# A change to a kernel

A Trainium2 kernel in raw Bass. Each change is traced through the code before it is run; then its result is given, and at the end why.

## The inputs

From the reference program:

~~~python
D_MODEL = 1024
BATCH = 1
SEQ = 256
DEPTH = 2
N_A = DEPTH // 2
N_B = DEPTH - N_A
HEAD_DIM = 64
MIX_WIDTH = D_MODEL
MEM_LEN = 256
MEM_HEADS = 4
MEM_WIDTH = MEM_HEADS * HEAD_DIM
MAIN_WIDTH = MIX_WIDTH - MEM_WIDTH
POOL_WINDOWS = (2, 4, 8, 16)
POOL_GROUPS = len(POOL_WINDOWS)
POOL_GROUP_DIM = MAIN_WIDTH // POOL_GROUPS
SWA_Q_HEADS = MAIN_WIDTH // HEAD_DIM
SWA_KV_HEADS = 4
SWA_GROUP = SWA_Q_HEADS // SWA_KV_HEADS
KV_WIDTH = 2 * SWA_KV_HEADS * HEAD_DIM
MEM_KV_WIDTH = 2 * MEM_WIDTH
WINDOW = 128
BLOCK = 128
D_FF = 4 * D_MODEL
EPS = 1e-6
DEPTH_2 = 1
HG_HEADS = 8
HG_DK = 128
HG_DV = 128
HG_WIDTH = HG_HEADS * HG_DK
HG_CHUNK = 64
AT_HEADS = 8
AT_DH = 128
AT_WIDTH = AT_HEADS * AT_DH
MOBA_BLOCK = 256
MOBA_TOPK = 3
Q_CHUNK = 16
REL_BUCKETS = 32
REL_MAX_DIST = 128
D_FF_2 = -(-8 * D_MODEL // (3 * 256)) * 256
N_BRANCH = 2
NORM_EPS = 1e-6
IN_COLS = sum(IN_SIZES)
IN_SPLITS = [int(s) for s in np.cumsum(IN_SIZES)[:-1]]
_drawn_inputs = setup_inputs
def setup_inputs(seed=0):
    out = dict(first_inputs(seed))
    for name, value in second_inputs(seed + 1).items():
        if name != "x":
            out[name + "_2"] = value
    return out
def setup_inputs(seed=0):
    import zlib
    import numpy as np
    out = dict(_drawn_inputs(seed))
    spreads = {}
    factors = {'norm_mix': 3.695,
     'pool_scale': 3.872,
     'kv_norm': 8.0,
     'k_norm': 8.0,
     'q_norm': 8.0,
     'sinks': 5.165,
     'mem_norm': 8.0,
     'mem_q_norm': 8.0,
     'mem_k_norm': 8.0,
     'attn_norm_g_2': 7.454,
     'hg_out_norm_g_2': 8.0,
     'q_norm_g_2': 8.0,
     'k_norm_g_2': 8.0,
     'rel_bias_table_2': 8.0,
     'ffn_norm_g_2': 7.092}
    for name, (base, spread) in spreads.items():
        noise = np.random.default_rng([zlib.crc32(name.encode()), seed]).standard_normal(out[name].shape)
        drawn = base * np.exp(spread * noise) if base else spread * noise
        out[name] = __import__('jax').numpy.asarray(drawn.astype(out[name].dtype))
    for name, factor in factors.items():
        out[name] = (out[name] * factor).astype(out[name].dtype)
    return out
~~~

## The kernel

This version passes the check below. Parts that the changes do not touch are left out, as marked.

~~~python
from contextlib import ExitStack
import numpy as np
import concourse.bass as bass
from concourse import mybir
F32 = mybir.dt.float32
F32R = mybir.dt.float32r
BF16 = mybir.dt.bfloat16
I32 = mybir.dt.int32
ALU = mybir.AluOpType
ACT = mybir.ActivationFunctionType
AX_X = mybir.AxisListType.X
P = 128
SEQ = 256
TILES = SEQ // P
D = 1024
DCH = D // P
EPS = 1e-6
NEG = -1.0e30
UNIT_K = 4
NCOL = 512
UNIT = UNIT_K * NCOL
RAW_SLOTS, PART_SLOTS = 4, 3
HI_AHEAD = (PART_SLOTS - 1) * UNIT_K
AT_CHUNKS = 32
DH = 64
SWA_HEADS, KV_HEADS, MEM_HEADS = 12, 4, 4
WINDOWS = (2, 4, 8, 16)
PG = 192
D_FF, D_FF2 = 4096, 2816
H2 = 8
BUCKETS = 32
LEVELS = (1, 2, 4, 8, 16, 32, 64)
GAIN_ROWS = {}
# ... lines 34 to 39 left out
N_GAINS = _at
GEMMS = {
# ... lines 42 to 52 left out
def h_slot(c):
    return 8 + c % (AT_CHUNKS - 8)
class Plan:
    def __init__(self):
        self.steps, self.units, self.groups, self.batches = [], [], [], []
        self.count = {}
        self.group_of = {}
        self.hs_last = {}
        self.prob_batch = {}
        self.closed = {}
    def tick(self, name):
        self.count[name] = self.count.get(name, 0) + 1
        return self.count[name]
    def now(self, name):
        return self.count.get(name, 0)
    def add(self, kind, **st):
        st["kind"] = kind
        st["at"] = dict(self.count)
        self.steps.append(st)
        return st
    def mm(self, gemm, ng, kq, need=(), between=()):
        needs = need if isinstance(need, dict) else {0: need}
        kch, cols, base, how = GEMMS[gemm]
        g = self.group_of.get((gemm, ng))
        if g is None:
            n0 = ng * NCOL
            g = dict(gemm=gemm, ng=ng, n0=n0, w=min(NCOL, cols - n0), kch=kch, how=how, index=len(self.groups),
                     engine="dve" if how in ("res", "gate", "ffg", "ffu") else "act", chunks=0)
            g["free"] = {e: sum(o["engine"] == e for o in self.groups[:-1]) for e in ("act", "dve")}
            self.groups.append(g)
            self.group_of[gemm, ng] = g
        first = kq * UNIT_K
        u = dict(index=len(self.units), gemm=gemm, k0=first, kn=min(UNIT_K, kch - first), n0=g["n0"], w=g["w"],
                 c0=self.now("chunk"))
        self.units.append(u)
        g["last_unit"] = u["index"] + 1
        for k in range(u["kn"]):
            self.tick("chunk")
            self.add("mm", unit=u, group=g, k=k, need=list(needs.get(k, ())), start=g["chunks"] == 0,
                     stop=g["chunks"] == kch - 1)
            g["chunks"] += 1
            if k < len(between) and between[k]:
                between[k]()
    def evac(self, gemm, ng, **more):
        g = self.group_of[gemm, ng]
        self.add("evac", group=g, **more)
        g["done"] = self.tick("evac_" + g["engine"])
        return ("evac_" + g["engine"], g["done"])
    def batch(self, src, dst, how, need, gains=None, scale=None, head=None, more=()):
        b = dict(index=len(self.batches), src=src, dst=dst, how=how, need=need, gains=gains, scale=scale, head=head,
                 splits=[(dst, gains), *more])
        b["act"] = self.tick("t_act")
        b["dve"] = self.tick("t_dve") if how == "split" else self.now("t_dve")
        if len(self.batches) >= 2:
            o = self.batches[-2]
            b["free"] = ("t_dve", o["dve"]) if o["how"] == "split" else ("t_act", o["act"])
        self.batches.append(b)
        self.tick("t_full")
        self.add("batch", batch=b)
        return b
    def split_ready(self):
        return ("t_dve", self.now("t_dve"))
def build_plan():
    pl = Plan()
    def col_of(gain, c=0):
        return GAIN_ROWS[gain][0] + c
    def turn(src, c, dst, need, gain=None, one_gain=False, also=()):
        def cols(g):
            return None if g is None else (col_of(g),) * 2 if one_gain else (col_of(g, c), col_of(g, c + 1))
        return lambda: pl.batch([(src, c), (src, c + 1)], dst + c, "split", need, gains=cols(gain),
                                more=[(d + c, cols(g)) for d, g in also])
    def plain(src, c, dst, need, gain=None, scale=None, how="plain"):
        return lambda: pl.batch([(src, c), (src, c + 1)], dst, how, need, gains=(col_of(gain),) * 2 if gain else None,
                                scale=scale)
    def stats(name, src, need):
        pl.tick("stats")
        pl.add("stats", n=pl.now("stats"), src=src, name=name, need=need)
    def head_squares(src, heads, need, off=0):
        n = pl.tick("headnorm")
        st = dict(n=n, src=src, heads=heads, off=off, need=need)
        pl.add("head_squares", **st)
        return lambda: (pl.tick("head_scaled"), pl.add("head_scale", **st)), ("head_normed", n)
    def scores(kind, h, **more):
        hd = dict(a=pl.tick("head"), type=kind, h=h, use6=pl.tick("use6"), full6=pl.tick("full6"), **more)
        pl.add("scores", head=hd)
        return hd
    def turn_probs(hd):
        pl.add("normalise", head=hd)
        hd["batch"] = pl.batch(None, None, "probs", ("probs_ready", hd["a"]), head=hd)
        pl.prob_batch[hd["a"]] = hd["batch"]["index"] + 1
    def values(hd, chunk):
        close = hd["type"] == "moba" or hd["h"] % 2 == 1
        if hd["type"] == "moba" or not close:
            values.use7 = pl.tick("use7")
        hi7 = pl.tick("hi7") if close else 0
        pl.tick("values")
        pl.add("values", head=hd, batch=hd["batch"], use7=values.use7, close=close, chunk=chunk, hi7=hi7)
        pl.closed[chunk] = ("free7", values.use7)
    def head_steps(heads):
        live = []
        for i in range(len(heads) + 3):
            def ahead(i=i):
                if i < len(heads):
                    live.append(scores(heads[i][0], heads[i][1], layer=heads[i][3]))
                if 2 <= i < len(heads) + 2:
                    turn_probs(live[i - 2])
            def behind(i=i):
                if i < len(heads):
                    pl.add("softmax", head=live[i])
                if i >= 3:
                    values(live[i - 3], heads[i - 3][2])
            yield ahead
            yield behind
    def woven_mm(order, steps):
        steps = list(steps)
        total = sum(min(UNIT_K, GEMMS[gm][0] - kq * UNIT_K) for gm, _, kq, *_ in order)
        at = 0
        def upto(n):
            nonlocal at
            while at < n and at < len(steps):
                steps[at]()
                at += 1
        seen = 0
        for gm, ng, kq, need, *after in order:
            kn = min(UNIT_K, GEMMS[gm][0] - kq * UNIT_K)
            pl.mm(gm, ng, kq, need() if callable(need) else need,
                  between=[lambda n=seen + k + 1: upto(n * len(steps) // total) for k in range(kn)])
            seen += kn
            for step in after:
                step()
        upto(len(steps))
    def halves(ready):
        return {0: [(ready[0], ready[1] - 1)], 2: [ready]}
    def pair(gemm, need, late=(), first_x=None):
        n = -(-GEMMS[gemm][0] // UNIT_K)
        ready = None
        for kq in range(n):
            pl.mm(gemm, 0, kq, need if kq == 0 else [ready] if ready else [],
                  between=[None] + list(late) if kq == 0 else ())
            if kq == 0 and late:
                ready = pl.split_ready()
            if kq == n - 1:
                done0 = pl.evac(gemm, 0)
                turns = first_x(done0) if first_x else []
            else:
                turns = []
            pl.mm(gemm, 1, kq, between=[None] + turns)
        return pl.split_ready(), pl.evac(gemm, 1)
    evens = (0, 2, 4, 6)
    AHEAD_1, SCALE_1 = 8, 3
    pl.add("gains", use6=pl.tick("use6"))
    pl.tick("full6")
    gains = ("free6", 1)
    for c in evens:
        turn("mem", c, 16, gains, "mem0")()
    first_mem = pl.split_ready()[1]
    need = {k: [("t_dve", first_mem - 3 + k // 2)] for k in (0, 2)}
    pl.mm("mem0", 0, 0, need, between=[turn("x", c, 0, gains, "mix0") for c in evens])
    r = pl.split_ready()
    stats("mem", "mem", ("mem_in", 16))
    pl.mm("mem0", 0, 1, between=[turn("mem", c, 24, gains, "mem1") for c in evens])
    kv_done = pl.evac("mem0", 0)
    stats("x0", "x", ("x_in", 16))
    scale_k, k_normed = head_squares("mkv0", 4, kv_done)
    pl.mm("in0", 1, 0, [r], between=[None, None, scale_k])
    pl.mm("in0", 1, 1, between=[plain("mkv0", 0, ("mkt0", 0), k_normed, "mk0")])
    hi_done = pl.evac("in0", 1)
    scale_q, q_normed = head_squares("nat", 4, hi_done, off=12)
    pl.mm("in0", 0, 0, between=[None, None, scale_q, plain("nat", 6, ("qt", 6), q_normed, "mq0")])
    pool_use = {}
    def pool_diff(gi):
        pl.tick("full6")
        pool_use[gi] = pl.tick("use6")
        pl.add("pool_diff", gi=gi, use6=pool_use[gi], need=("evac_act", pl.group_of["in0", 0]["done"]),
               full6=pl.now("full6"))
    def pool_mix(gi):
        pl.tick("full7")
        pl.tick("hi7")
        pl.add("pool_mix", gi=gi, use7=pl.tick("use7"), hi7=pl.now("hi7"), full7=pl.now("full7"), diff=pool_use[gi])
        return ("free7", pl.now("use7"))
# ... lines 233 to 235 left out
    def pool_pair(gi):
        def go():
            pool_diff(gi)
            if gi:
                mixed[gi - 1] = pool_mix(gi - 1)
        return go
# ... lines 242 to 247 left out
    mix = mixed[3]
    def mlp(l, first, done1, gain, first_x):
        stats(gain, "x", done1)
        for half in (0, 1):
            up, down = f"up{l}{half}", f"down{l}{half}"
            def finish(ng):
                n = pl.tick("squares")
                pl.evac(up, ng, hs=n)
                return ng, n
            def turns(ng, n):
                def go(pr):
                    b = pl.batch([(("hs", (n - 1) % 2), pr), (("hs", (n - 1) % 2), pr + 1)],
                                 h_slot(half * 16 + ng * 4 + pr), "split", ("squared", n))
                    pl.hs_last[n] = b["index"] + 1
                return [lambda: go(0), None, lambda: go(2)]
# ... lines 263 to 291 left out
    def first_half(gain, dst=0, also=()):
        return lambda done0: [turn("x", c, dst, done0, gain, also=also) for c in (0, 2)]
# ... lines 294 to 296 left out
    pl.mm("out0", 1, 1, between=[None] + first_half("mlp0")(done0))
    first, done1 = pl.split_ready(), pl.evac("out0", 1)
    first, done1 = mlp(0, first, done1, "mlp0", first_half("kv", 16, [(0, "mix1")]))
    stats("mix1", "x", done1)
    pl.mm("kv", 0, 0, halves(first), between=[None] + [turn("x", c, 16, done1, "kv", also=[(0, "mix1")]) for c in (4, 6)])
    r = pl.split_ready()
    pl.mm("in1", 1, 0)
    pl.mm("kv", 0, 1, [r])
    kv_done = pl.evac("kv", 0)
    scale_k, k_normed = head_squares("kvn", 4, kv_done)
    dups = [plain("kdup", pr, ("kt1", pr), k_normed, "k") for pr in (0, 2)]
    pl.mm("in1", 1, 1, between=[None, None, scale_k])
    hi_done = pl.evac("in1", 1)
    scale_q, q_normed = head_squares("nat", 8, hi_done, off=8)
    pl.mm("in1", 0, 0, between=[dups[0], dups[1], None, scale_q])
    steps = list(head_steps([("mem", h, 14 + h // 2, 1) for h in range(4)] +
                            [("swa", h, 8 + h // 2, 1) for h in (8, 9, 10, 11, *range(8))]))
    low = {}
    def low_squares():
        low["scale"], low["normed"] = head_squares("nat", 8, pl.evac("in1", 0), off=0)
    qs = [plain("nat", 6, ("qt", 6), q_normed, "mq1"), plain("nat", 4, ("qt", 4), q_normed, "q")]
    woven_mm([("in1", 0, 1, (), low_squares)], [qs[0], qs[1]] + steps[:AHEAD_1])
    for i, st in enumerate(steps[AHEAD_1:16]):
        if i == SCALE_1:
            low["scale"]()
        st()
    for pr in (0, 2):
        plain("nat", pr, ("qt", pr), low["normed"], "q")()
    for st in steps[16:24]:
        st()
    woven_mm([("out1", 0, 1, {k: [pl.closed[12 + k]] for k in range(UNIT_K)}), ("out1", 1, 1, ())], steps[24:])
    mix = ("free7", pl.now("use7"))
    pl.mm("out1", 0, 0, [mix])
    done0 = pl.evac("out1", 0)
    pl.mm("out1", 1, 0, between=[None] + first_half("mlp1")(done0))
    first, done1 = pl.split_ready(), pl.evac("out1", 1)
    first, done1 = mlp(1, first, done1, "mlp1", first_half("attn2"))
    stats("attn2", "x", done1)
    pl.add("second_block")
    todo = []
    def run(n=1):
        while n and todo:
            step = todo.pop(0)
            if step:
                step()
                n -= 1
    uses = {}
    def level(l, j):
        k = 6 + pl.tick("levels") % 2
        use, full = pl.tick(f"use{k}"), pl.tick(f"full{k}")
        uses[l, j] = (k, use)
        if l == 1:
            scaled = [uses[0, 2 * j], uses[0, 2 * j + 1]]
        else:
            scaled = [uses[l - 1, j if l <= len(LEVELS) else j // 2]] if l else []
        pl.add("level", l=l, j=j, bank=k, use=use, full=full, scaled=scaled)
    def out_heads(q, t):
        k = 6 + t
        pl.tick(f"full{k}")
        pl.add("hg_out", q=q, t=t, bank=k, use=pl.tick(f"use{k}"), full=pl.now(f"full{k}"))
    def bias_rows():
        pl.tick("full6")
        pl.add("bias_rows", use6=pl.tick("use6"), full6=pl.now("full6"))
    def hg_norm():
        pl.add("hg_norm", n=pl.tick("headnorm"))
        pl.tick("head_scaled")
    def after_group(ng, need):
        nat2 = ("nat2", ng % 2)
        half, sec = ng % 2, ng // 2
        if sec == 0:
            todo.extend(plain(nat2, pr, ("q2", 4 * half + pr), need, scale=P ** -0.5) for pr in (0, 2))
        elif sec == 1:
            todo.extend(plain(nat2, pr, ("f2", 4 * half + pr), need, how="forget") for pr in (0, 2))
        elif sec == 2 and half:
            todo.append(bias_rows)
            for l in range(len(LEVELS) + 2):
                for j in range(2 if 1 <= l <= len(LEVELS) else 4):
                    todo.append(lambda l=l, j=j: level(l, j))
                    if 1 <= l <= len(LEVELS):
                        todo.append(lambda: None)
            for q in (0, 1):
                for t in (0, 1):
                    todo.append(lambda q=q, t=t: out_heads(q, t))
            todo.append(hg_norm)
        elif sec in (3, 4):
            norm = dict(n=0)
            def squares():
                norm["n"] = pl.tick("headnorm")
                pl.add("head_squares2", n=norm["n"], slot=ng % 2, need=need)
            def scale():
                pl.tick("head_scaled")
                pl.add("head_scale2", n=norm["n"], slot=ng % 2)
            nm, g = ("aq", "q2") if sec == 3 else ("ak", "k2")
            todo[1:1] = [squares]
            todo[4:4] = [scale]
            todo[6:6] = [lambda pr=pr: plain(nat2, pr, (nm, 4 * half + pr), ("head_normed", norm["n"]), g)()
                         for pr in (0, 2)]
        elif sec == 6:
            todo.append(lambda: pl.add("hg_gate", slot=ng % 2, half=half, n=pl.tick("hg_gate"), need=need))
        if ng == 13:
            todo.append(lambda: pl.add("bias_tiles"))
            todo.append(None)
            todo.extend(head_steps([("moba", h, 8 + h, 2) for h in range(H2)]))
    pl.mm("w2", 0, 0, halves(first), between=[None] + [turn("x", c, 0, done1, "attn2") for c in (4, 6)])
    r = pl.split_ready()
    pl.mm("w2", 1, 0)
    for ng in range(18):
        for kq in (0, 1):
            if ng > 1 or kq:
                pl.mm("w2", ng, kq, [r], between=[run] * UNIT_K)
        while ng == 14 and None in todo:
            step = todo.pop(0)
            if step:
                step()
        after_group(ng, pl.evac("w2", ng))
    while todo:
        run()
    hg_done = ("hg_gated", pl.now("hg_gate"))
    gates = [lambda g=g, h=h: pl.add("gates", branch=g, half=h, n=pl.tick("gates")) for g, h in ((1, 0), (1, 1), (0, 0), (0, 1))]
    turn_oh = [turn("oh", c, 0, hg_done, "hg", one_gain=True) for c in evens]
    closed = [{k: [pl.closed[8 + 4 * kq + k]] for k in range(UNIT_K)} for kq in (0, 1)]
    pl.mm("bat", 0, 0, closed[0], between=[turn_oh[0], gates[0], turn_oh[1]])
    pl.mm("bat", 0, 1, closed[1], between=[gates[1], turn_oh[2], None, turn_oh[3]])
    pl.evac("bat", 0)
    r = pl.split_ready()
    pl.mm("bat", 1, 0, between=[gates[2], None, gates[3]])
    pl.mm("bat", 1, 1)
    pl.evac("bat", 1)
    m_first, done1 = pair("bhg", [r], first_x=lambda done0: [turn("gate", c, 0, done0) for c in (0, 2)])
    first, done1 = pair("out2", halves(m_first), [turn("gate", c, 0, done1) for c in (4, 6)], first_x=first_half("ffn2"))
    stats("ffn2", "x", done1)
    def turns_g(ng, n, w, need):
        def go(pr):
            b = pl.batch([(("hs2", (n - 1) % 2), pr), (("hs2", (n - 1) % 2), pr + 1)], 8 + 4 * ng + pr, "split", need)
            pl.hs_last["g", n] = b["index"] + 1
        return [lambda: go(0), None, (lambda: go(2)) if w > 2 * P else None]
    last = None
    for ng in range(-(-D_FF2 // NCOL)):
# ... lines 435 to 461 left out
    steps, hi, lo, c = [], 0, 0, 0
    for st in pl.steps:
# ... lines 464 to 472 left out
    pl.steps = steps
    return pl
def two_blocks_kernel(nc, a, out, scratch):
    pl = build_plan()
    steps = pl.steps
    with ExitStack() as ctx:
        base = (nc.sbuf_base + 63) // 64 * 64
        room = nc.sbuf_usable_end - base - 64
        ctx.enter_context(nc.sbuf_tensor("whole_map", [P, room // 4], F32))
        def at(name, off, shape, dt=F32):
            return nc.alloc_sbuf_tensor_at(name, [P, *shape], dt, offset=base + off)
        o = 0
# ... lines 485 to 502 left out
        nat = at("nat", o, [TILES, D])
        mem = at("mem_sb", o, [TILES, D])
        hs = at("hs", o, [2, TILES, NCOL]); o += 8192
        qt = at("qt", o, [8, SEQ])
        square = at("square", o, [D // 2])
# ... lines 508 to 532 left out
        bank = [ctx.enter_context(nc.psum_tensor(f"bank{i}", [P, 512], F32)) for i in range(8)]
        S = {n: ctx.enter_context(nc.semaphore(n)) for n in (
# ... lines 535 to 544 left out
        raw_in = [ctx.enter_context(nc.semaphore(f"raw_in{i}")) for i in range(RAW_SLOTS)]
        def wait(eng, need):
            eng.wait_ge(S[need[0]], need[1])
        SSQ, VAR, RSTD = 0, 16, 32
        HSS, HVAR, HR, HALF = 48, 80, 112, 144
        AM, AN, AL, AR, AE = 176, 182, 188, 194, 200
        def col(c, n=1):
            return stat[:, c:c + n]
        norm_no = {st["name"]: st["n"] for st in steps if st["kind"] == "stats"}
        norm_of = {"mem0": "mem", "mem1": "mem", "in0": "x0", "kv": "mix1", "in1": "mix1", "w2": "attn2",
                   "ffg": "ffn2", "ffu": "ffn2", "up00": "mlp0", "up01": "mlp0", "up10": "mlp1", "up11": "mlp1"}
        def rstd_col(gemm):
            return RSTD + 2 * (norm_no[norm_of[gemm]] - 1)
# ... lines 558 to 567 left out
        def unit_ap(buf, slot, u):
            return buf[:, slot, 0:u["kn"] * u["w"]].rearrange("p (k n) -> p k n", k=u["kn"])
        def acc(g, t):
            return bank[2 * (g["index"] % 2) + t]
        def t_bank(b):
            return bank[4 + b["index"] % 2]
        natural = {"x": x, "mem": mem, "nat": nat, "oh": oh, "mkv0": mkv[0], "mkv1": mkv[1], "kvn": kvn}
        slotted = {"hs": hs, "nat2": nat2, "hs2": hs2}
        turned = {"qt": qt, "kt1": kt1, "mkt0": mkt[0], "mkt1": mkt[1], "q2": q2, "f2": f2, "aq": aq, "ak": ak}
        def chunk_of(src, t):
            name, c = src
            if name == "kdup":
                return kdup[:, t, c].rearrange("p two d -> p (two d)")
            if name == "gate":
                return gate[:, 0, t, c * P:(c + 1) * P]
            if isinstance(name, tuple):
                return slotted[name[0]][:, name[1], t, c * P:(c + 1) * P]
            return natural[name][:, t, c * P:(c + 1) * P]
        def segments(kind):
            return ((0, 0, 256), (1, 256, 256)) if kind == "mem" else ((0, 0, 128), (1, 128, 256))
        def prob_blocks(kind):
            if kind == "mem":
                return tuple((t * 256 + m * P, m, m * 256 + t * P, t) for m in (0, 1) for t in (0, 1))
            return ((0, 0, 0, 0), (128, 0, 128, 1), (256, 1, 256, 1))
        def scores_buf(hd):
            return (sc2 if hd["type"] == "moba" else sc)[:, (hd["a"] - 1) % 3]
        def pt_buf(hd):
            return (pt2 if hd["type"] == "moba" else pt)[:, (hd["a"] - 1) % 2]
        def pool_pieces(gi):
            cut = P if gi % 2 == 0 else P // 2
            for c0, c1 in ((0, cut), (cut, PG)):
                f = PG * gi + c0
                yield c0, c1, slice(f % P, f % P + c1 - c0), f // P
        def settle(eng, st):
            for name, count in (("t_full", "t_full"), ("full6", "full6"), ("full7", "full7"), ("values_done", "values"),
                                ("evac_dve", "evac_dve")):
                if st["at"].get(count):
                    eng.wait_ge(S[name], st["at"][count])
# ... lines 606 to 608 left out
        def _(sp):
# ... lines 610 to 612 left out
            for st in steps:
                if st["kind"] == "split_hi" and st["k"] == 0:
# ... lines 615 to 619 left out
                    src = weights[u["gemm"]][u["k0"] * P:(u["k0"] + u["kn"]) * P, n0:n0 + u["w"]]
                    sp.dma_start(unit_ap(raw, slot, u), src.rearrange("(k p) n -> p k n", p=P)).then_inc(raw_in[slot], 16)
                    if u["index"] == 0:
                        sp.dma_start(x[:], a["x"][0].rearrange("(t p) d -> p t d", p=P)).then_inc(S["x_in"], 16)
                elif st["kind"] == "store":
                    wait(sp, st["need"])
                    h = slice(st["half"] * NCOL, (st["half"] + 1) * NCOL)
                    sp.dma_start(out[0].rearrange("(t p) d -> p t d", p=P)[:, :, h], x[:, :, h]).then_inc(S["out_stored"], 16)
            sp.wait_ge(S["out_stored"], 32)
        @block.gpsimd
        def _(pool):
            chain = [0]
            def link(ins):
                ins.then_inc(S["pool_chain"], 1)
                chain[0] += 1
                pool.wait_ge(S["pool_chain"], chain[0])
            link(pool.memset(stat[:, HALF:HALF + 32], -0.5))
            for st in steps:
                kind = st["kind"]
                if kind == "stats":
                    c = 2 * (st["n"] - 1)
                    pool.wait_ge(S["squares_summed"], st["n"])
                    link(pool.tensor_scalar(col(VAR + c, 2), col(SSQ + c, 2), 1.0 / D, EPS, ALU.mult, ALU.add))
                    pool.tensor_tensor(col(RSTD + c, 2), col(VAR + c, 2), col(HALF, 2), ALU.pow
                                       ).then_inc(S["rstd_ready"], 1)
                    if st["name"] == "mlp0":
                        settle(pool, st)
                        pool.dma_start(dist[:], a["dist"]).then_inc(S["swa_in"], 16)
                elif kind in ("head_squares", "head_squares2", "hg_norm"):
                    cols = {"head_squares": TILES * st.get("heads", 0), "head_squares2": TILES * 4, "hg_norm": TILES * H2}[kind]
                    pool.wait_ge(S["head_squares"], st["n"])
                    link(pool.tensor_scalar(col(HVAR, cols), col(HSS, cols), 1.0 / (DH if kind == "head_squares" else P), EPS,
                                            ALU.mult, ALU.add))
                    pool.tensor_tensor(col(HR, cols), col(HVAR, cols), col(HALF, cols), ALU.pow
                                       ).then_inc(S["head_rstd"], 1)
                elif kind == "evac" and st["group"]["how"] == "relu":
                    h = hs[:, (st["hs"] - 1) % 2]
                    pool.wait_ge(S["evac_act"], st["group"]["done"])
                    pool.tensor_tensor(h, h, h, ALU.mult).then_inc(S["squared"], 1)
                elif kind == "second_block":
                    settle(pool, st)
                    pool.wait_ge(S["rstd_ready"], st["at"]["stats"])
                    link(pool.memset(tab[BUCKETS:BUCKETS + 1], NEG))
                    pool.dma_start(tab[0:BUCKETS], a["rel_bias_table_2"]).then_inc(S["block2_in"], 16)
                    pool.dma_start(hot[0:BUCKETS + 1], a["hot"]).then_inc(S["block2_in"], 16)
                    pool.dma_start(lmask[:], a["lmask"]).then_inc(S["block2_in"], 16)
                elif kind == "bias_rows":
                    pool.wait_ge(S["free6"], st["use6"])
                    pool.dma_start(scratch, rrow[0:H2, :]).then_inc(S["bias_out"], 16)
                elif kind == "bias_tiles":
                    settle(pool, st)
                    pool.wait_ge(S["bias_out"], 16)
                    src = bass.AP(tensor=scratch.tensor, offset=0, ap=[[1, P], [384, H2], [1, SEQ]])
                    pool.dma_start(ebias[:], src).then_inc(S["bias_in"], 16)
            pool.wait_ge(S["bias_out"], 16)
        @block.scalar
        def _(act):
            chain = [0]
            def tick(ins):
                ins.then_inc(S["act_chain"], 1)
                chain[0] += 1
            for st in steps:
# ... lines 682 to 695 left out
                elif kind == "stats":
                    wait(act, st["need"])
                    if st["n"] > 1:
                        act.wait_ge(S["squares_summed"], st["n"] - 1)
# ... lines 700 to 712 left out
                elif kind == "evac" and st["group"]["how"] in ("nat", "relu", "w2", "ffg"):
# ... lines 714 to 735 left out
                    else:
# ... lines 737 to 742 left out
                        elif sec >= 7:
                            dst = gate[:, sec - 7, :, cols]
                            if ng == 14:
                                act.wait_ge(S["free6"], st["at"]["use6"] - 0)
                                act.wait_ge(S["free7"], st["at"]["use7"] - 0)
                        else:
                            dst = nat2[:, ng % 2]
                        if st["at"].get("t_full"):
                            act.wait_ge(S["t_full"], st["at"]["t_full"])
                        if sec == 6:
                            act.wait_ge(S["head_normed"], st["at"]["head_scaled"])
                    for t in range(TILES):
                        ins = act.activation(dst[:, t, :], acc(g, t)[:, 0:w], func, scale=col(r + t))
# ... lines 756 to 786 left out
                elif kind == "softmax":
                    st = st["head"]
                    buf, s = scores_buf(st), (st["a"] - 1) % 3
                    act.wait_ge(S["bias_neg"], st["a"])
                    for i, (t, c0, n) in enumerate(segments(st["type"])):
                        ins = act.activation(buf[:, c0:c0 + n], buf[:, c0:c0 + n], ACT.Exp,
                                             scale=1.0 if st["type"] == "moba" else DH ** -0.5,
                                             bias=col(AN + 2 * s + i), accum_out=col(AL + 2 * s + i))
                    if st["type"] == "swa":
                        act.wait_ge(S["sink_in"], 16)
                        ins = act.activation(col(AE + 2 * s, 2), col(AN + 2 * s, 2), ACT.Exp,
                                             bias=sink[:, st["h"]:st["h"] + 1])
                    ins.then_inc(S["probs_raw"], 1)
                elif kind == "values" and st["close"]:
                    act.wait_ge(S["values_done"], st["head"]["a"])
                    act.activation(at_hi[:, st["chunk"], :], bank[7][:, 0:SEQ], ACT.Copy).then_inc(S["hi7"], 1)
                elif kind == "pool_mix":
                    act.wait_ge(S["full7"], st["full7"])
                    for i, (c0, c1, rows, ch) in enumerate(pool_pieces(st["gi"])):
                        gc = GAIN_ROWS["pool"][0] + ch
                        ins = act.activation(at_hi[rows, 8 + ch, :], bank[7][rows, i * SEQ:(i + 1) * SEQ], ACT.Copy,
                                             scale=gt[rows, gc:gc + 1])
                    ins.then_inc(S["hi7"], 1)
                elif kind in ("head_squares2", "hg_norm"):
                    act.wait_ge(S["head_rstd"], st["n"] - 1)
                    act.wait_ge(S["head_normed"], st["at"]["head_scaled"])
                    if kind == "hg_norm":
                        act.wait_ge(S["free6"], st["at"]["use6"])
                        act.wait_ge(S["free7"], st["at"]["use7"])
                    else:
                        wait(act, st["need"])
                    for half in range(2 if kind == "hg_norm" else 1):
                        for t in range(TILES):
# ... lines 820 to 827 left out
                        if half == 0 and kind == "hg_norm":
                            tick(ins)
                            act.wait_ge(S["act_chain"], chain[0])
                    ins.then_inc(S["head_squares"], 1)
                    act.wait_ge(S["head_squares"], st["n"])
                elif kind == "hg_gate":
                    wait(act, st["need"])
                    if st["n"] > 1:
                        act.wait_ge(S["hg_gated"], st["n"] - 1)
# ... lines 837 to 842 left out
        def _(pe):
            def take_bank(k, use):
                if use > 1:
                    pe.wait_ge(S[f"free{k}"], use - 1)
            for st in steps:
# ... lines 848 to 852 left out
                elif kind == "mm":
                    u, g = st["unit"], st["group"]
                    for need in st["need"]:
                        wait(pe, need)
                    pe.wait_ge(S["w_lo_ready"], u["c0"] + st["k"] + 1)
                    if st["start"]:
# ... lines 859 to 873 left out
                elif kind == "batch":
                    b = st["batch"]
                    wait(pe, b["need"])
                    if b["how"] != "probs" and b["src"][0][0] in ("x", "mem"):
                        wait(pe, (b["src"][0][0] + "_in", 16))
                    if "free" in b:
                        wait(pe, b["free"])
                    tb = t_bank(b)
                    if b["how"] == "probs":
# ... lines 883 to 890 left out
                elif kind == "pool_diff":
                    pe.wait_ge(S["pool_in"], 48)
                    wait(pe, st["need"])
                    take_bank(6, st["use6"])
                    gi = st["gi"]
# ... lines 896 to 928 left out
                elif kind == "values":
                    hd = st["head"]
                    h = hd["h"]
                    take_bank(7, st["use7"])
                    pe.wait_ge(S["t_act"], st["batch"]["act"])
                    rows = slice(DH * (h % 2), DH * (h % 2) + DH)
                    if hd["type"] == "mem":
# ... lines 936 to 974 left out
                elif kind == "hg_out":
                    take_bank(st["bank"], st["use"])
                    pe.wait_ge(S["evac_act"], pl.group_of["w2", 5]["done"])
                    pe.wait_ge(S["free6"], last_level[6])
                    pe.wait_ge(S["free7"], last_level[7])
                    for i in range(4):
                        h = 4 * st["q"] + i
# ... lines 982 to 989 left out
        def _(dve):
            chain = [0]
            def tick(ins):
                ins.then_inc(S["dve_chain"], 1)
                chain[0] += 1
            def link(ins):
                tick(ins)
                dve.wait_ge(S["dve_chain"], chain[0])
            for st in steps:
# ... lines 999 to 1060 left out
                elif kind == "evac" and st["group"]["how"] in ("ffg", "ffu"):
# ... lines 1062 to 1064 left out
                    if g["how"] == "ffg":
                        dve.wait_ge(S["sigmoid_ready"], n)
                        if n > 2:
                            dve.wait_ge(S["t_full"], pl.hs_last["g", n - 2])
                        else:
                            settle(dve, st)
                    else:
                        dve.wait_ge(S["unit_used"], g["last_unit"])
                        dve.wait_ge(S["evac_dve"], g["done"] - 1)
                    for t in range(TILES):
                        other = sig2[:, t, 0:w] if g["how"] == "ffg" else buf[:, t, 0:w]
                        ins = dve.scalar_tensor_tensor(buf[:, t, 0:w], acc(g, t)[:, 0:w], col(r + t), other,
                                                       ALU.mult, ALU.mult)
                    ins.then_inc(S["evac_dve"], 1)
                elif kind == "head_squares":
                    src, heads, n = natural[st["src"]], st["heads"], st["n"]
                    cols = slice(st["off"] * DH, (st["off"] + heads) * DH)
                    wait(dve, st["need"])
                    settle(dve, st)
                    if n > 1:
                        dve.wait_ge(S["head_rstd"], n - 1)
                    for t in range(TILES):
                        link(dve.tensor_tensor(square[:, 0:heads * DH], src[:, t, cols], src[:, t, cols], ALU.mult))
                        ins = dve.tensor_reduce(col(HSS + t * heads, heads),
                                                square[:, 0:heads * DH].rearrange("p (h d) -> p h d", d=DH), AX_X, ALU.add)
                        if t == 0:
                            link(ins)
                    ins.then_inc(S["head_squares"], 1)
                elif kind == "head_scale":
                    src, heads, n = natural[st["src"]], st["heads"], st["n"]
                    cols = slice(st["off"] * DH, (st["off"] + heads) * DH)
                    dve.wait_ge(S["head_rstd"], n)
                    for t in range(TILES):
                        s_ = src[:, t, cols].rearrange("p (h d) -> p h d", d=DH)
                        r_ = col(HR + t * heads, heads).unsqueeze(2).to_broadcast([P, heads, DH])
                        if src is kvn:
                            both = [P, heads, 2, DH]
                            ins = dve.tensor_tensor(kdup[:, t], s_.unsqueeze(2).to_broadcast(both),
                                                    r_.unsqueeze(2).to_broadcast(both), ALU.mult)
                        else:
                            ins = dve.tensor_tensor(s_, s_, r_, ALU.mult)
                    ins.then_inc(S["head_normed"], 1)
                elif kind in ("head_scale2", "hg_norm"):
                    n_h = 4 if kind == "head_scale2" else H2
                    src = nat2[:, st["slot"]] if kind == "head_scale2" else oh
                    dve.wait_ge(S["head_rstd"], st["n"])
                    for t in range(TILES):
                        s_ = src[:, t, :].rearrange("p (h d) -> p h d", d=P)
                        r_ = col(HR + t * n_h, n_h).unsqueeze(2).to_broadcast([P, n_h, P])
                        ins = dve.tensor_tensor(s_, s_, r_, ALU.mult)
                    ins.then_inc(S["head_normed"], 1)
                elif kind == "hg_gate":
                    cols = slice(st["half"] * NCOL, (st["half"] + 1) * NCOL)
                    dve.wait_ge(S["hg_sig"], st["n"])
                    dve.wait_ge(S["head_normed"], st["at"]["head_scaled"])
                    link(dve.tensor_tensor(oh[:, :, cols], oh[:, :, cols], nat2[:, st["slot"]], ALU.mult))
                    dve.tensor_tensor(oh[:, :, cols], oh[:, :, cols], sgt[:], ALU.mult).then_inc(S["hg_gated"], 1)
                elif kind == "pool_diff":
                    s = 2 * (st["gi"] % 2)
                    dve.wait_ge(S["full6"], st["full6"])
                    if st["gi"] > 1:
                        dve.wait_ge(S["full7"], st["gi"] - 1)
                    dve.tensor_copy(dt[:, s, :], bank[6][:, 0:SEQ])
                    dve.tensor_copy(dt[0:PG - P, s + 1, :], bank[6][0:PG - P, SEQ:2 * SEQ]).then_inc(S["free6"], 1)
                elif kind == "pool_mix":
                    dve.wait_ge(S["hi7"], st["hi7"])
                    for i, (c0, c1, rows, ch) in enumerate(pool_pieces(st["gi"])):
                        gc = GAIN_ROWS["pool"][0] + ch
                        ins = dve.scalar_tensor_tensor(at_lo[rows, 8 + ch, :], bank[7][rows, i * SEQ:(i + 1) * SEQ],
                                                       gt[rows, gc:gc + 1], at_hi[rows, 8 + ch, :].bitcast(F32),
                                                       ALU.mult, ALU.subtract)
                    ins.then_inc(S["free7"], 1)
                elif kind == "values" and st["close"]:
                    c = st["chunk"]
                    dve.wait_ge(S["hi7"], st["hi7"])
                    dve.scalar_tensor_tensor(at_lo[:, c, :], bank[7][:, 0:SEQ], 1.0, at_hi[:, c, :].bitcast(F32),
                                             ALU.mult, ALU.subtract).then_inc(S["free7"], 1)
                elif kind == "softmax":
                    st = st["head"]
                    kd, buf, s = st["type"], scores_buf(st), (st["a"] - 1) % 3
                    dve.wait_ge(S["full6"], st["full6"])
                    if st["a"] > 3:
                        dve.wait_ge(S["t_full"], pl.prob_batch[st["a"] - 3])
                    if kd == "mem":
                        ins = dve.tensor_copy(buf[:, 0:512], bank[6][:, 0:512])
                    elif kd == "swa":
                        dve.wait_ge(S["swa_in"], 16)
                        slope = 2.0 ** (-8.0 * (st["h"] + 1) / SWA_HEADS)
                        ins = dve.scalar_tensor_tensor(buf[:, 0:384], dist[:], -slope * DH ** 0.5, bank[6][:, 0:384],
                                                       ALU.mult, ALU.add)
                    else:
                        dve.wait_ge(S["bias_in"], 16)
# ... lines 1157 to 1182 left out
                elif kind == "bias_rows":
                    dve.wait_ge(S["full6"], st["full6"])
                    dve.tensor_copy(rrow[0:H2, :], bank[6][0:H2, 0:384]).then_inc(S["free6"], 1)
                elif kind == "level":
                    l = st["l"]
# ... lines 1188 to 1243 left out
def gain_rows(inputs):
    i = {k: np.asarray(v) for k, v in inputs.items()}
    rows = [i["norm_mix"], i["kv_norm"], i["mem_norm"], i["norm_mlp"], i["attn_norm_g_2"], i["ffn_norm_g_2"],
            i["hg_lb_gamma_2"], i["pool_scale"], i["hg_out_norm_g_2"], i["q_norm_g_2"], i["k_norm_g_2"]]
    for v in (i["k_norm"], i["q_norm"], i["mem_q_norm"][0], i["mem_q_norm"][1], i["mem_k_norm"][0], i["mem_k_norm"][1]):
        rows += [v, v]
    return np.concatenate([r.reshape(-1) for r in rows]).reshape(N_GAINS, P)
INPUTS = ["x", "mem", "w_in", "pool_w", "w_kv", "sinks", "w_mem_kv", "w_out", "w_up", "w_down", "w_in_2",
          "rel_bias_table_2", "w_branch_hg_2", "w_branch_attn_2", "w_out_2", "w_ffn_gate_2", "w_ffn_up_2",
          "w_ffn_down_2"]
def kernel(**inputs):
# ... lines 1255 to 1258 left out
    for name, v in [*((n, inputs[n]) for n in INPUTS), ("gains", gain_rows(inputs)), *shape_constants().items()]:
        v = np.ascontiguousarray(v)
        arrays[f"in_{name}"] = v
        aps[name] = nc.dram_tensor(f"in_{name}", v.shape, mybir.dt.from_np(v.dtype), kind="ExternalInput").ap()
    out = nc.dram_tensor("out_0", (1, SEQ, D), F32, kind="ExternalOutput").ap()
    scratch = nc.dram_tensor("bias_scratch", (H2, 384), F32, kind="Internal").ap()
# ... lines 1265 to 1267 left out
~~~

## The check

Each version is built for the chip and then run in the instruction-level simulator with its race detector on. The run must end, and the outputs must be finite and agree with the reference within bounds. A version can fail by a data race, a semaphore race, a deadlock, NaN or inf, wrong values, a read of memory that it has not written, or a refusal by the build. The simulator fills memory that was never written with NaN and refuses most reads of bytes that still belong to an earlier tile.

## Change 1, to the kernel above

~~~diff
--- before.py
+++ after.py
@@ -128,10 +128,15 @@
         pl.tick("stats")
         pl.add("stats", n=pl.now("stats"), src=src, name=name, need=need)
     def head_squares(src, heads, need, off=0):
-        n = pl.tick("headnorm")
-        st = dict(n=n, src=src, heads=heads, off=off, need=need)
-        pl.add("head_squares", **st)
-        return lambda: (pl.tick("head_scaled"), pl.add("head_scale", **st)), ("head_normed", n)
+        first, second, scale, normed = head_norm(src, heads, need, off)
+        first()
+        second()
+        return scale, normed
+    def head_norm(src, heads, need, off=0):
+        st = dict(src=src, heads=heads, off=off, need=need)
+        st["n"] = n = pl.tick("headnorm")
+        squares = [lambda t=t: pl.add("head_squares", t=t, **st) for t in range(TILES)]
+        return *squares, lambda: (pl.tick("head_scaled"), pl.add("head_scale", **st)), ("head_normed", n)
     def scores(kind, h, **more):
         hd = dict(a=pl.tick("head"), type=kind, h=h, use6=pl.tick("use6"), full6=pl.tick("full6"), **more)
         pl.add("scores", head=hd)
@@ -144,25 +149,30 @@
         close = hd["type"] == "moba" or hd["h"] % 2 == 1
         if hd["type"] == "moba" or not close:
             values.use7 = pl.tick("use7")
-        hi7 = pl.tick("hi7") if close else 0
+        pl.add("values", head=hd, batch=hd["batch"], use7=values.use7)
         pl.tick("values")
-        pl.add("values", head=hd, batch=hd["batch"], use7=values.use7, close=close, chunk=chunk, hi7=hi7)
-        pl.closed[chunk] = ("free7", values.use7)
+        return [lambda: take_values(hd, chunk, values.use7)] if close else []
+    def take_values(hd, chunk, use7):
+        pl.add("take_values", head=hd, chunk=chunk, hi7=pl.tick("hi7"))
+        pl.closed[chunk] = ("free7", use7)
     def head_steps(heads):
-        live = []
-        for i in range(len(heads) + 3):
+        live, left = [], []
+        for i in range(len(heads) + 4):
             def ahead(i=i):
                 if i < len(heads):
                     live.append(scores(heads[i][0], heads[i][1], layer=heads[i][3]))
                 if 2 <= i < len(heads) + 2:
                     turn_probs(live[i - 2])
+                while left:
+                    left.pop()()
             def behind(i=i):
                 if i < len(heads):
                     pl.add("softmax", head=live[i])
-                if i >= 3:
-                    values(live[i - 3], heads[i - 3][2])
+                if 3 <= i < len(heads) + 3:
+                    left.extend(values(live[i - 3], heads[i - 3][2]))
             yield ahead
-            yield behind
+            if i < len(heads) + 3:
+                yield behind
     def woven_mm(order, steps):
         steps = list(steps)
         total = sum(min(UNIT_K, GEMMS[gm][0] - kq * UNIT_K) for gm, _, kq, *_ in order)
@@ -199,7 +209,7 @@
             pl.mm(gemm, 1, kq, between=[None] + turns)
         return pl.split_ready(), pl.evac(gemm, 1)
     evens = (0, 2, 4, 6)
-    AHEAD_1, SCALE_1 = 8, 3
+    AHEAD_1 = 7
     pl.add("gains", use6=pl.tick("use6"))
     pl.tick("full6")
     gains = ("free6", 1)
@@ -311,19 +321,18 @@
     pl.mm("in1", 0, 0, between=[dups[0], dups[1], None, scale_q])
     steps = list(head_steps([("mem", h, 14 + h // 2, 1) for h in range(4)] +
                             [("swa", h, 8 + h // 2, 1) for h in (8, 9, 10, 11, *range(8))]))
-    low = {}
-    def low_squares():
-        low["scale"], low["normed"] = head_squares("nat", 8, pl.evac("in1", 0), off=0)
+    low = []
+    def low_norm():
+        low.extend(head_norm("nat", 8, pl.evac("in1", 0), off=0))
     qs = [plain("nat", 6, ("qt", 6), q_normed, "mq1"), plain("nat", 4, ("qt", 4), q_normed, "q")]
-    woven_mm([("in1", 0, 1, (), low_squares)], [qs[0], qs[1]] + steps[:AHEAD_1])
-    for i, st in enumerate(steps[AHEAD_1:16]):
-        if i == SCALE_1:
-            low["scale"]()
-        st()
-    for pr in (0, 2):
-        plain("nat", pr, ("qt", pr), low["normed"], "q")()
-    for st in steps[16:24]:
-        st()
+    woven_mm([("in1", 0, 1, (), low_norm)], [qs[0], qs[1]] + steps[:AHEAD_1])
+    between = {AHEAD_1 + 1: lambda: low[0](), AHEAD_1 + 3: lambda: low[1](), AHEAD_1 + 6: lambda: low[2](),
+               AHEAD_1 + 8: lambda: plain("nat", 0, ("qt", 0), low[3], "q")(),
+               15: lambda: plain("nat", 2, ("qt", 2), low[3], "q")()}
+    for i in range(AHEAD_1, 24):
+        if i in between:
+            between[i]()
+        steps[i]()
     woven_mm([("out1", 0, 1, {k: [pl.closed[12 + k]] for k in range(UNIT_K)}), ("out1", 1, 1, ())], steps[24:])
     mix = ("free7", pl.now("use7"))
     pl.mm("out1", 0, 0, [mix])
@@ -374,6 +383,7 @@
                     todo.append(lambda l=l, j=j: level(l, j))
                     if 1 <= l <= len(LEVELS):
                         todo.append(lambda: None)
+            todo.append(None)
             for q in (0, 1):
                 for t in (0, 1):
                     todo.append(lambda q=q, t=t: out_heads(q, t))
@@ -395,7 +405,6 @@
             todo.append(lambda: pl.add("hg_gate", slot=ng % 2, half=half, n=pl.tick("hg_gate"), need=need))
         if ng == 13:
             todo.append(lambda: pl.add("bias_tiles"))
-            todo.append(None)
             todo.extend(head_steps([("moba", h, 8 + h, 2) for h in range(H2)]))
     pl.mm("w2", 0, 0, halves(first), between=[None] + [turn("x", c, 0, done1, "attn2") for c in (4, 6)])
     r = pl.split_ready()
@@ -404,6 +413,7 @@
         for kq in (0, 1):
             if ng > 1 or kq:
                 pl.mm("w2", ng, kq, [r], between=[run] * UNIT_K)
+        if ng in (14,16,17): print("todo", ng, len(todo), None in todo)
         while ng == 14 and None in todo:
             step = todo.pop(0)
             if step:
@@ -645,7 +655,7 @@
                     if st["name"] == "mlp0":
                         settle(pool, st)
                         pool.dma_start(dist[:], a["dist"]).then_inc(S["swa_in"], 16)
-                elif kind in ("head_squares", "head_squares2", "hg_norm"):
+                elif kind in ("head_squares", "head_squares2", "hg_norm") and st.get("t") != 0:
                     cols = {"head_squares": TILES * st.get("heads", 0), "head_squares2": TILES * 4, "hg_norm": TILES * H2}[kind]
                     pool.wait_ge(S["head_squares"], st["n"])
                     link(pool.tensor_scalar(col(HVAR, cols), col(HSS, cols), 1.0 / (DH if kind == "head_squares" else P), EPS,
@@ -797,7 +807,7 @@
                         ins = act.activation(col(AE + 2 * s, 2), col(AN + 2 * s, 2), ACT.Exp,
                                              bias=sink[:, st["h"]:st["h"] + 1])
                     ins.then_inc(S["probs_raw"], 1)
-                elif kind == "values" and st["close"]:
+                elif kind == "take_values":
                     act.wait_ge(S["values_done"], st["head"]["a"])
                     act.activation(at_hi[:, st["chunk"], :], bank[7][:, 0:SEQ], ACT.Copy).then_inc(S["hi7"], 1)
                 elif kind == "pool_mix":
@@ -1077,19 +1087,20 @@
                                                        ALU.mult, ALU.mult)
                     ins.then_inc(S["evac_dve"], 1)
                 elif kind == "head_squares":
-                    src, heads, n = natural[st["src"]], st["heads"], st["n"]
+                    src, heads, n, t = natural[st["src"]], st["heads"], st["n"], st["t"]
                     cols = slice(st["off"] * DH, (st["off"] + heads) * DH)
-                    wait(dve, st["need"])
-                    settle(dve, st)
-                    if n > 1:
-                        dve.wait_ge(S["head_rstd"], n - 1)
-                    for t in range(TILES):
-                        link(dve.tensor_tensor(square[:, 0:heads * DH], src[:, t, cols], src[:, t, cols], ALU.mult))
-                        ins = dve.tensor_reduce(col(HSS + t * heads, heads),
-                                                square[:, 0:heads * DH].rearrange("p (h d) -> p h d", d=DH), AX_X, ALU.add)
-                        if t == 0:
-                            link(ins)
-                    ins.then_inc(S["head_squares"], 1)
+                    if t == 0:
+                        wait(dve, st["need"])
+                        settle(dve, st)
+                        if n > 1:
+                            dve.wait_ge(S["head_rstd"], n - 1)
+                    link(dve.tensor_tensor(square[:, 0:heads * DH], src[:, t, cols], src[:, t, cols], ALU.mult))
+                    ins = dve.tensor_reduce(col(HSS + t * heads, heads),
+                                            square[:, 0:heads * DH].rearrange("p (h d) -> p h d", d=DH), AX_X, ALU.add)
+                    if t == TILES - 1:
+                        ins.then_inc(S["head_squares"], 1)
+                    else:
+                        link(ins)
                 elif kind == "head_scale":
                     src, heads, n = natural[st["src"]], st["heads"], st["n"]
                     cols = slice(st["off"] * DH, (st["off"] + heads) * DH)
@@ -1134,7 +1145,7 @@
                                                        gt[rows, gc:gc + 1], at_hi[rows, 8 + ch, :].bitcast(F32),
                                                        ALU.mult, ALU.subtract)
                     ins.then_inc(S["free7"], 1)
-                elif kind == "values" and st["close"]:
+                elif kind == "take_values":
                     c = st["chunk"]
                     dve.wait_ge(S["hi7"], st["hi7"])
                     dve.scalar_tensor_tensor(at_lo[:, c, :], bank[7][:, 0:SEQ], 1.0, at_hi[:, c, :].bitcast(F32),
~~~

### Trace

1. Diff, hunk by hunk.
 - `head_squares` becomes a wrapper over `head_norm`, which returns two square closures (t=0, 1), a scale closure and the `("head_normed", n)` need.
 - `values` keeps only the PE work. A new step `take_values` holds the evacuation of bank 7 into `at_hi`/`at_lo`, with `hi7` and `free7`.
 - `head_steps` keeps pending takes in `left`, runs them in the next `ahead`, and has one trip more.
 - `AHEAD_1` becomes 7 and `SCALE_1` goes.
 - Layer 1 low q heads: a dict `between` places two squares, the scale and two `plain` batches among `steps[7:24]`.
 - A `None` marker moves from before the moba heads to before `out_heads`, and a `print` is added.
 - Pool skips `head_squares` with t equal to 0.
 - ACT and DVE take their branches on `take_values`. DVE squares one t per step.

2. `head_norm` returns. `return *squares, lambda: (...), ("head_normed", n)` gives 2+1+1 = 4 items. The lambda body ends at its closing bracket, so the four-way unpacking in `head_squares` fits. `n` is put in `st` before any closure runs. The t=0 and t=1 steps both carry `n`, and `head_scale` carries no `t`. Pool's `st.get("t") != 0` is true for t=1 and for `head_squares2` and `hg_norm`, where it is None. One pool computation per n remains.

3. DVE squares. At t=0 the needs, `settle` and `head_rstd >= n-1` are waited on. The multiply is linked, the reduce is linked, and t=1 later overwrites `square` after that link. At t=1 the reduce increments `head_squares` by 1 once. Softmax work between the two halves uses score buffers and `AM..AE` columns 176 and up, while `HSS` is 48..79. With 8 heads, columns 48..63 are written. No overlap is found.

4. Could the split values lose a lambda's `use7`? The lambda reads `values.use7` only when called. `behind` i=4 runs values for head 1 (close) and appends; `ahead` i=5 pops it before `behind` i=5 can tick `use7` for head 2. The value read is therefore the right one. For moba each head closes, and the same order holds. On PE, the next first use of bank 7 does `take_bank(7, use)` and waits `free7 >= use-1`, which DVE posts in `take_values` after `hi7`. ACT waits `values_done >= a`. The chain PE, ACT, DVE, PE is complete, and the DVE read follows ACT's through `hi7`, so the bank is not accessed by two engines together.

5. Last trips. With 12 heads, `range(16)` is used: i=14 runs values for head 11, and i=15 has `ahead` only, draining `left`. `behind` is not yielded at 15. The steps number 31. `mix` is taken after `steps[24:]`, so it counts every use.

6. Is `pl.closed[12..15]` set when the `out1` list is built? Chunks 14 and 15 close with mem heads 1 and 3, chunk 12 with list entry 5 and chunk 13 with entry 7. Entry 7 has values at `behind` 10, index 21, and its take at `ahead` 11, index 22. The range runs to 23, so the key exists.

7. The dict `between`, evaluated with `AHEAD_1 = 7`: the keys are 8 (square t=0), 10 (square t=1), 13 (scale), `AHEAD_1 + 8` = 15 (`plain("nat", 0, ("qt", 0), ...)`) and literal 15 (`plain("nat", 2, ("qt", 2), ...)`). Two keys are equal. In a Python dict display the later value replaces the earlier one, with no error. So the loop at i=15 calls only the batch for nat chunks 2 and 3.

8. What did the removed code do? It ran `for pr in (0, 2): plain("nat", pr, ("qt", pr), low["normed"], "q")()`, two batches. Now qt chunks 0 and 1 receive no layer 1 transpose. `qs` writes qt 6,7 and 4,5; the surviving entry writes 2,3. No other printed line turns nat 0 into `qt` 0 in layer 1, and layer 0 turned only `("qt", 6)`.

9. Who reads those chunks? nat holds q heads of 64 columns, two per 128 chunk, so heads 0..3 occupy chunks 0 and 1. The swa entries for heads 0..3 are list positions 8..11, scored at indices 16, 18, 20, 22. The PE scores lines are left out, but the q operand of those heads can only be the transposed nat 0,1.

10. Which bytes lie there? `qt = at("qt", o, [8, SEQ])` and next `square = at("square", o, [D // 2])` share `o`. `square` is 512 x 4 = 2048 bytes, exactly qt chunks 0 and 1 (256 x 4 = 1024 bytes each). The 8-head square at t=1 filled all 512 columns at index 10. The bytes are therefore written and finite: squared natural-layout values of tile 1, not the transposed normalised queries. That excludes an unwritten read.

11. Is the stale read racing with the DVE write? The surviving batch waits `head_normed >= n`; that follows `head_rstd`, which follows `head_squares`, posted after the square work. PE takes that batch at 15 before scores at 16, in PE program order. PE's reads of those bytes are thus ordered after the writes.

12. Does a missing batch block a wait? `t_full`, `t_act`, `t_dve` and `free` values come from plan ticks taken inside `pl.batch`, and an uncalled closure ticks nothing. Bank parity comes from `len(self.batches)`. Counts stay consistent, so no hang follows.

13. The `None` move. After ng 5 the list holds 1+4+28+4 = 37 items, then the marker, then 4 `out_heads` and `hg_norm`. Groups 6..9 add 16 and group 12 adds 1, for 59 items, against 64 slots in groups 6..13. `out_heads` are past before the evacuation of ng 14 under both placements, so the drain loop finds no marker. The `print` only writes text.

14. Size of the error. Four of twelve swa heads in layer 1 attend with squares of other tokens' features as queries. With `q_norm` and `k_norm` at factor 8 the softmax is sharp, so the picked keys differ and the error passes through `out1` into the residual. Could it overflow? The max and sink lines are left out; ordinary sharp scores of similar size are already handled there, so finite results are likelier than inf.

15. Weighing. The duplicated key is certain on every schedule and drops one needed batch. The split values and squares close through `free7`, `hi7` and `dve_chain`. The expected result is a run that ends with finite but wrong outputs; inf from the sink exponent is a small alternative.

Verdict before the run: it gives wrong values (chance of passing: 3 in 100).

### Result

The version read memory that it had not written, or went out of bounds.

~~~text
RuntimeError: Attempt to read data for sbuf tensor qt_69 (id: 27) accessed memory that's potentially conflicting with
  - square_70 (line 493, 
~~~

## Trying a fix

Steps 7 to 10 found it: the keys `AHEAD_1 + 8` and `15` are equal, so `qt` chunks 0 and 1 get no batch. The message's `qt_69` read meets bytes that `square_70` still owns. Its text breaks off after "line 493". Both batches are needed before index 16.

~~~diff
--- before.py
+++ after.py
@@ -328,6 +328,5 @@
     woven_mm([("in1", 0, 1, (), low_norm)], [qs[0], qs[1]] + steps[:AHEAD_1])
     between = {AHEAD_1 + 1: lambda: low[0](), AHEAD_1 + 3: lambda: low[1](), AHEAD_1 + 6: lambda: low[2](),
-               AHEAD_1 + 8: lambda: plain("nat", 0, ("qt", 0), low[3], "q")(),
-               15: lambda: plain("nat", 2, ("qt", 2), low[3], "q")()}
+               AHEAD_1 + 8: lambda: [plain("nat", pr, ("qt", pr), low[3], "q")() for pr in (0, 2)]}
     for i in range(AHEAD_1, 24):
         if i in between:
~~~

One key now issues both batches before index 16, in the order the passing version had, after the scale at 13. Writing `qt` chunks 0 and 1 takes their bytes back from `square`, ordered through `head_normed`. Batch counts and bank parity come from `pl.batch` itself. The remaining risk is a second fault in the deferred `take_values` or the split squares that the early stop hid; their printed waits close, so it weighs little. Chance of passing: 88 in 100.

The patched version passed the check.

The run confirms that the merged key cures the fault: both batches are called again and the check passes; the patched version was not run on a chip. It adds no waits except those that the restored batch brings, and it undoes no part of the change. The first try's "Both batches are needed before index 16" is too strong: the batch for nat chunks 2 and 3 serves heads 4 to 7, whose scores start at index 24. The debugging `print` remains.

## Why change 1 failed

The deciding rule comes from the check: most reads of bytes that still belong to an earlier tile are refused, even when the bytes are written and finite. The swa scores for head 0, at index 16, likely make such a refused read; the PE lines are left out.

Before the change, `for pr in (0, 2)` called both batches ahead of `steps[16]`, and no dict key could drop one. The batch for nat chunks 0 and 1 wrote `qt` over the squares after `head_normed`, so the scores read bytes under the name last written there.

A chip would be harmed too. By the code, heads 0 to 3 would take squares as queries. The numerical result was not run.

The trace in hindsight. Steps 7 to 10 found the lost batch and the shared bytes, but step 10 drew a wrong conclusion: "The bytes are therefore written and finite ... That excludes an unwritten read." The bytes were indeed written and finite. The error was to take this as excluding a refused read, as if written bytes may be read under any name. The check text says the simulator "refuses most reads of bytes that still belong to an earlier tile", and the two `at(...)` lines give these bytes two names. That rule stops the run at the first read that it refuses, before any output is compared, so the refused read comes ahead of wrong values. Steps 14 and 15 then weighed wrong values against inf and left this refusal out.

Step 5 is also false. The list has 4 mem and 12 swa heads, 16 in all, so `range(len(heads) + 4)` makes 20 trips and 39 steps, not 16 trips and 31. The take of the last head falls in `ahead` 19. The conclusion about `mix` stands. The indices in steps 6 and 9 are right.

To carry over. When a schedule dict mixes computed and literal keys, evaluate every key, because a duplicate silently drops a step. When the dropped step was the writer of a buffer that overlays another, and the other was written last on those bytes, forecast the checker's refusal of the read under the first buffer's name before wrong values, since the check refuses most such reads.
